# A change to a kernel

A Trainium2 kernel in raw Bass. Each change is traced through the code before it is run; then its result is given, and at the end why.

## The inputs

From the reference program:

~~~python
D_MODEL = 2048
BATCH = 1
SEQ = 256
DEPTH = 1
CTX_LEN = 256
GRID_W = 64
ATTN_HEADS = 8
ATTN_HEAD_DIM = 64
ATTN_VALUE_DIM = 2 * ATTN_HEAD_DIM
ATTN_WIDTH = ATTN_HEADS * ATTN_VALUE_DIM
QK_WIDTH = 2 * ATTN_HEADS * ATTN_HEAD_DIM
ROPE_THETA = 10000.0
Q_BLOCK = 128
POOL_WINDOWS = (2, 4, 8, 16)
POOL_GROUPS = len(POOL_WINDOWS)
POOL_WIDTH = D_MODEL // 2
POOL_GROUP_DIM = POOL_WIDTH // POOL_GROUPS
N_BRANCHES = 2
D_FF = 4 * D_MODEL
EPS = 1e-6
Q_OFF = 0
K_OFF = Q_OFF + QK_WIDTH
V_OFF = K_OFF + QK_WIDTH
P_OFF = V_OFF + ATTN_WIDTH
G_OFF = P_OFF + POOL_WIDTH
IN_WIDTH = G_OFF + N_BRANCHES * D_MODEL
DEPTH_2 = 2
N_MIXERS = 3
HEAD_DIM = 64
ROPE_DIM = HEAD_DIM // 4
ROPE_THETA_2 = 500000.0
NORM_EPS = 1e-5
A_HEADS = D_MODEL // HEAD_DIM
A_KV_HEADS = A_HEADS // 8
A_GROUP = A_HEADS // A_KV_HEADS
A_WIDTH = A_HEADS * HEAD_DIM
A_KV_WIDTH = A_KV_HEADS * HEAD_DIM
A_IN = 2 * A_WIDTH + 2 * A_KV_WIDTH
A_WINDOW = 128
A_QBLOCK = 128
B_HEADS = D_MODEL // HEAD_DIM
def setup_inputs(seed=0):
    out = dict(first_inputs(seed))
    for name, value in second_inputs(seed + 1).items():
        if name != "x":
            out[name + "_2"] = value
    return out
def setup_inputs(seed=0):
    import zlib
    import numpy as np
    out = dict(_drawn_inputs(seed))
    spreads = {}
    factors = {'q_norm_w': 4.414,
     'k_norm_w': 3.638,
     'lambda_q1': 8.0,
     'lambda_q2': 3.935,
     'norm_w_2': 8.0,
     'final_norm_w_2': 2.784,
     'a_sinks_2': 8.0,
     'b_cmp_k_pos_2': 8.0,
     'b_cmp_k_w1_2': 3.632,
     'b_cmp_k_w2_2': 3.637,
     'b_cmp_v_pos_2': 6.603}
    for name, (base, spread) in spreads.items():
        noise = np.random.default_rng([zlib.crc32(name.encode()), seed]).standard_normal(out[name].shape)
        drawn = base * np.exp(spread * noise) if base else spread * noise
        out[name] = __import__('jax').numpy.asarray(drawn.astype(out[name].dtype))
    for name, factor in factors.items():
        out[name] = (out[name] * factor).astype(out[name].dtype)
    return out
~~~

## The kernel

This version passes the check below. Parts that the changes do not touch are left out, as marked.

~~~python
from contextlib import ExitStack
import concourse.bass as bass
import concourse.mybir as mybir
import numpy as np
F32, F32R, I32 = mybir.dt.float32, mybir.dt.float32r, mybir.dt.int32
ACT = mybir.ActivationFunctionType
ALU = mybir.AluOpType
AX = mybir.AxisListType
P = 128
D = 2048
KT = D // P
NW = 512
UK = 4
L = 256
T = L // P
HEADS1, VD = 8, 128
W1 = 1024
EPS1, EPS2 = 1e-6, 1e-5
LAM_INIT = 0.8 - 0.6
HD = 64
KVG = 4
HG = 8
NC = 15
NEG = -1.0e30
# ... lines 25 to 29 left out
UNIT, GROUP = {}, {}
UNITS = _g = 0
for _name, _nu, _ng in PHASES:
    UNIT[_name], GROUP[_name] = UNITS, _g
    UNITS, _g = UNITS + _nu, _g + _ng
FRONT = [("u", 0), ("u", 1), ("k", 0), ("k", 1), ("q", 0), ("q", 1), ("v", 0), ("v", 1)]
FRONT_COLS = {"q": 0, "k": W1, "v": 2 * W1, "u": 3 * W1}
FRONT_CONDITIONS = (1, 1, 2, 2, 2, 0, 0, 0)
FRONT_PRODUCTS = [(b, rows) for b, (name, _) in enumerate(FRONT) for rows in range(2 if name in "kv" else 1)]
CONDITIONS1 = 8
COND = {"front": 0, "att": 32, "up": 64, "wo": 80}
CONDITIONS_FIRST = 8
CONDITIONS_AT = [n for _ in range(3) for n in FRONT_CONDITIONS] + 8 * [0] + 64 * [1]
LOADS = CONDITIONS_FIRST * ["mod"]
for _u in range(UNITS):
# ... lines 45 to 51 stand in the diff
for _name, _nb in BUILDS:
    BUILD[_name] = _b
    _b += _nb
RMS = {"rows": 0, "att1": 1, "mlp": 25, "a": 26, "b": 27, "final": 28}
# ... lines 56 to 64 left out
V_NORM1, V_NORM2, V_NORM_A, V_NORM_B, V_POOL, V_SUBLN, V_KPOS, V_VPOS, V_END = 0, 16, 32, 48, 64, 72, 73, 89, 105
# ... lines 66 to 70 left out
def dit_kernel(nc, a, out):
    ctx = ExitStack()
    sb = lambda n, s, d=F32: ctx.enter_context(nc.sbuf_tensor(n, s, d))
    sem = lambda n: ctx.enter_context(nc.semaphore(n))
    v3 = lambda ap, n: ap.rearrange("p (t n) -> p t n", n=n)
# ... lines 76 to 78 left out
    xhi = sb("xhi", [P, KT, L], F32R)
    xlo = sb("xlo", [P, KT, L], F32R)
# ... lines 81 to 83 left out
    with nc.sbuf_tensor("front", [P, 8192], F32), nc.sbuf_tensor("ghi", [P, KT, L], F32R) as ghi, \
# ... lines 85 to 90 left out
    res, rows, big = arena[:, 0:4096], arena[:, 4096:8192], arena[:, 8192:16384]
    res3, rows3 = v3(res, D), v3(rows, D)
    ident = sb("ident", [P, P])
    cols1 = sb("cols1", [P, P])
    cols2 = sb("cols2", [P, V_END])
# ... lines 96 to 113 left out
    rcos, rsin = v3(big[:, 2816:3200], HD), v3(big[:, 3200:3584], HD)
    posf, ang, angk, invf = (v3(big[:, 3584 + 16 * n:3600 + 16 * n], ROT) for n in range(4))
    scale_ctx, shift_ctx = big[:, 3648:3664], big[:, 3664:3680]
    junk = big[:, 4096:6144]
    qk6 = v3(qkv[:, 0:6144], W1)
    v1 = v3(qkv[:, 6144:10240], W1)
    u_rows = v3(big[:, 6144:8192], W1)
    front_out = {("q", 0): qk6[:, 0:2], ("k", 0): qk6[:, 2:4], ("k", 1): qk6[:, 4:6], ("v", 0): v1[:, 0:2], ("v", 1): v1[:, 2:4],
                 ("u", 0): u_rows}
    gates = v3(big, 2 * D)
    dT = v3(res[:, 2048:4096], L)
# ... lines 125 to 133 stand in the diff
    slab = v3(rows[:, 1024:1792], P)
    slabT = rows[:, 2304:3072]
    orow, osq = v3(rows[:, 3840:4096], VD), rows[:, 3200:3328]
    modrow2 = rows[:, 3328:3840]
    upa, upb = v3(res[:, 0:1024], NW), v3(res[:, 1024:2048], NW)
    yacc = v3(big[:, 0:4096], D)
    ga_b, gm_b = qkv[:, 4096:6144], qkv[:, 6144:8192]
    modrow3 = qkv[:, 8192:8704]
    hid = v3(rows[:, 0:2048], W1)
    q2, z2 = v3(big[:, 0:4096], D), v3(big[:, 4096:8192], D)
# ... lines 144 to 148 left out
    mean_o, rstd_o = silu_c[:, 0, 14:15], silu_c[:, 0, 15:16]
# ... lines 150 to 186 left out
    acc = ctx.enter_context(nc.psum_tensor("acc", [P, 4, NW], F32))
    turn = ctx.enter_context(nc.psum_tensor("turn", [P, 2, NW], F32))
    aux = ctx.enter_context(nc.psum_tensor("aux", [P, 2, NW], F32))
    aux_flat = aux[:, :, :].rearrange("p b n -> p (b n)")
    turn_flat = turn[:, :, :].rearrange("p b n -> p (b n)")
    raw_in = [sem(f"raw_in{i}") for i in range(4)]
    hi_ready, lo_ready = sem("hi_ready"), sem("lo_ready")
    units_used, cond_used, shared_done = sem("units_used"), sem("cond_used"), sem("shared_done")
    acc_freed = sem("acc_freed")
    turned = sem("turned")
    hi_rounded, xt_ready = sem("hi_rounded"), sem("xt_ready")
    act_chain, dve_chain = sem("act_chain"), sem("dve_chain")
    params_in, setup_turned, cols_ready = sem("params_in"), sem("setup_turned"), sem("cols_ready")
    silu_exp, modw_ready = sem("silu_exp"), sem("modw_ready")
    sumsq_ready, mean_ready, rstd_ready = sem("sumsq_ready"), sem("mean_ready"), sem("rstd_ready")
    normed, normed_act = sem("normed"), sem("normed_act")
    modcol_ready, modcol_taken = sem("modcol_ready"), sem("modcol_taken")
    modrow_ready, bias_in, c_in, rows_in = sem("modrow_ready"), sem("bias_in"), sem("c_in"), sem("rows_in")
    cond_ready, lam_done, sin_arg, sin_done = sem("cond_ready"), sem("lam_done"), sem("sin_arg"), sem("sin_done")
    lam_sum, half_set = sem("lam_sum"), sem("half_set")
    pool_in, pooled, pooled_copied = sem("pool_in"), sem("pooled"), sem("pooled_copied")
    slab_ready, slab_turned, slabT_ready = sem("slab_ready"), sem("slab_turned"), sem("slabT_ready")
# ... lines 209 to 214 stand in the diff
    weighted, final_act, final_dve = sem("weighted"), sem("final_act"), sem("final_dve")
    masks_in, roped, dup_ready, norm_set = (sem(n) for n in ("masks_in", "roped", "dup_ready", "norm_set"))
    flat_turned, flat_copied, norm_turned, norm_copied = (sem(n) for n in (
        "flat_turned", "flat_copied", "norm_turned", "norm_copied"))
    scored, topped, sink_set, exped, weighed, summed, round_summed, taken, gate_tanh, o_ready, o_hi = (sem(n) for n in (
        "scored", "topped", "sink_set", "exped", "weighed", "summed", "round_summed", "taken", "gate_tanh", "o_ready", "o_hi"))
    probs_turned = sem("probs_turned0"), sem("probs_turned1")
    probsT_ready = sem("probsT_act"), sem("probsT_dve")
    cmp_scored, cmp_topped, cmp_exped, cmp_weighed, cmp_pT_ready, v_wide_ready = (sem(n) for n in (
        "cmp_scored", "cmp_topped", "cmp_exped", "cmp_weighed", "cmp_pT_ready", "v_wide_ready"))
    cmp_w_in, blk_ready, hid_ready = (sem(n) for n in ("cmp_w_in", "blk_ready", "hid_ready"))
    gelu_x, gelu_arg, gelu_tanh, gelu_done, hT_turned, hT_ready, cmp_out, cmp_stored = (sem(n) for n in (
        "gelu_x", "gelu_arg", "gelu_tanh", "gelu_done", "hT_turned", "hT_ready", "cmp_out", "cmp_stored"))
    gated, fin_in, out_sent = sem("gated"), sem("fin_in"), sem("out_sent")
    def front_destination(p):
        b, rows = FRONT_PRODUCTS[p % 12]
        name, j = FRONT[b]
        return front_out[name, rows][:, :, j * NW:(j + 1) * NW]
    def front_done(eng, p):
        (quarter, n) = divmod(p, 12)
        b, rows = FRONT_PRODUCTS[n]
# ... lines 236 to 238 left out
        else:
            eng.wait_ge(units_used, 2 * (8 * quarter + b) + 2)
    def chained(eng, signal):
        count = [0, 0]
        def link(ins, i=None):
# ... lines 244 to 256 left out
    def _(sp):
        count = {"load": 0, "plain": 0, "mod": 0}
        def load(kind, src, narrow=False):
# ... lines 260 to 269 left out
            sp.dma_start(to, src.rearrange("(k p) n -> p k n", p=P)).then_inc(raw_in[n % 4], 16)
# ... lines 271 to 280 left out
        def load_unit(src, narrow=False):
# ... lines 282 to 297 left out
                c0 = FRONT_COLS[name] + j * NW
                load_unit(a["w_in"][quarter * 512:(quarter + 1) * 512, c0:c0 + NW])
        for h in range(HEADS1):
            for k in range(4):
# ... lines 302 to 308 stand in the diff
                load_unit(a["w_o"][k * 512:(k + 1) * 512, j * NW:(j + 1) * NW])
        for e in range(8):
            for n in range(2):
                for k in range(4):
                    load_unit(a["w_ff1"][k * 512:(k + 1) * 512, e * W1 + n * NW:e * W1 + (n + 1) * NW])
            for n in range(4):
                for k in range(2):
                    load_unit(a["w_ff2"][e * W1 + k * 512:e * W1 + (k + 1) * 512, n * NW:(n + 1) * NW])
        column_blocks(a["a_w_in"], 1, c0=D)
        column_blocks(a["a_w_in"], 4)
        column_blocks(a["a_w_in"], 4, c0=D + 2 * KVG * HD)
# ... lines 320 to 333 left out
    def _(pool):
# ... lines 335 to 352 left out
        for dst, src in small:
            slow = {"allow_slow_non_contiguous": True} if dst.dtype == I32 else {}
            pool.dma_start(dst, src, **slow).then_inc(params_in, 16)
        pool.wait_ge(half_set, 1)
        def root_of_output(n, i=None):
            pool.wait_ge(mean_ready, plus(n + 1, 3, i))
            pool.tensor_tensor(rstd_o, mean_o, neghalf[:, 0:1], ALU.pow).then_inc(rstd_ready, 1)
        def root(n, width, i=None, per=0):
# ... lines 361 to 368 stand in the diff
            root_of_output(RMS["att1"] + 2, h)
            root_of_output(RMS["att1"] + 3, h)
# ... lines 371 to 377 stand in the diff
        pool.wait_ge(acc_freed, GROUP["wo"])
        pool.dma_start(res3, a["x"].rearrange("(t p) n -> p t n", p=P)).then_inc(x_in, 16)
        root(RMS["mlp"], 2)
        pool.wait_ge(xt_ready, BUILD["hidden"])
# ... lines 382 to 410 left out
    def _(act):
# ... lines 412 to 414 left out
        def split_halves(first, n, i=None, per=0, loads=0):
            loads = loads or per
            for k, half in ((h // 2, h % 2) for h in range(first, first + n)):
                if k < UNITS:
# ... lines 419 to 421 left out
                    if k >= 2:
                        act.wait_ge(units_used, plus(2 * k - 3 + half, 2 * per, i))
                    on = slice(half * UK // 2, (half + 1) * UK // 2)
                    act.activation(whi[:, k % 2, on], raw[:, n % 4, on], ACT.Copy).then_inc(hi_ready, 1)
        def split(u, n, i=None, per=0, loads=0):
            split_halves(2 * u, 2 * n, i, per, loads)
        def group_done(last, i=None, per=0):
            act.wait_ge(units_used, plus(2 * last + 2, 2 * per, i))
        def banks(g):
            return acc[:, 2 * (g % 2):2 * (g % 2) + 2, :]
        def build(g, k, dst, scale=None, shift=None, i=None, per=0):
            bank = turn[:, g % 2, :]
            act.wait_ge(turned, plus(g + 1, per, i))
            out2 = dst[:, k:k + 2, :].rearrange("p k n -> p (k n)")
            if scale is None:
                act.activation(out2, bank, ACT.Copy).then_inc(hi_rounded, 1)
            elif shift is None:
                for n in range(2):
                    ins = act.activation(dst[:, k + n, :], bank[:, n * L:(n + 1) * L], ACT.Copy, scale=scale(k + n))
                ins.then_inc(hi_rounded, 1)
            else:
                if g % 8 >= 2:
                    act.wait_ge(xt_ready, g - 1)
                for n in range(2):
                    ins = act.activation(mtmp[:, g % 2, n * L:(n + 1) * L], bank[:, n * L:(n + 1) * L],
                                         ACT.Identity, scale=scale(k + n), bias=shift(k + n))
                link(ins)
                act.activation(out2, mtmp[:, g % 2, :], ACT.Copy).then_inc(hi_rounded, 1)
        act.dma_start(ident[:, :], a["c_ident"]).then_inc(c_in, 16)
# ... lines 451 to 454 left out
        act.activation(cols1[:, :], aux[:, 0, 0:P], ACT.Copy).then_inc(cols_ready, 1)
# ... lines 456 to 458 left out
        for i in range(4):
            if i > 0:
                act.wait_ge(sumsq_ready, i)
            act.activation(junk, arena[:, i * D:(i + 1) * D], ACT.Square, accum_out=lam[:, 4 + i:5 + i]).then_inc(sumsq_ready, 1)
        def copy_front_condition(m):
            act.wait_ge(cond_used, 4 * m + 4)
            act.wait_ge(modcol_ready, 1 + m)
            act.activation(modrow1, aux[:, 0, :], ACT.Copy).then_inc(modrow_ready, 1)
        def front_build(n):
            quarter, rows, pair = n // 4, n // 2 % 2, n % 2
            scale, shift = ((scale_x, shift_x), (scale_ctx, shift_ctx))[rows]
            dst = (xhi[:, 4 * quarter + 2 * pair:4 * quarter + 2 * pair + 2, :], chi[:, 2 * pair:2 * pair + 2, :])[rows]
            act.wait_ge(turned, n + 1)
            act.wait_ge(cond_ready, quarter + 1)
            if n >= 2:
                act.wait_ge(xt_ready, n - 1)
            if rows:
                act.wait_ge(units_used, 16 * quarter)
            for c in range(2):
                kt = 4 * quarter + 2 * pair + c
                ins = act.activation(mtmp[:, n % 2, c * L:(c + 1) * L], turn[:, n % 2, c * L:(c + 1) * L], ACT.Identity,
                                     scale=scale[:, kt:kt + 1], bias=shift[:, kt:kt + 1])
            link(ins)
            act.activation(dst.rearrange("p k n -> p (k n)"), mtmp[:, n % 2, :], ACT.Copy).then_inc(hi_rounded, 1)
        def take_product(p):
            front_done(act, p)
            act.activation(front_destination(p), banks(p), ACT.Copy).then_inc(acc_freed, 1)
        copy_front_condition(0)
        act.wait_ge(setup_turned, 2)
        act.activation(cols2[:, :], turn[:, 0, 0:V_END], ACT.Copy).then_inc(cols_ready, 1)
# ... lines 489 to 493 left out
        for quarter in range(4):
            for b in range(8):
# ... lines 496 to 515 left out
                    act.activation(ropc[:, :, :], angk, ACT.Sin).then_inc(sin_done, 1)
                if quarter == 3 and b in (3, 4):
                    for n in range(2 * (b - 3), 2 * (b - 3) + 2):
                        act.wait_ge(pooled, n + 1)
# ... lines 520 to 526 stand in the diff
                act.wait_ge(max1, plus(t + 1, T, h))
                for c in range(2):
                    ins = act.activation(prob[:, c, :], turn[:, c, :], ACT.Exp, scale=HD ** -0.5,
                                         bias=lam[:, c:c + 1], accum_out=lam[:, 2 + c:3 + c])
                ins.then_inc(exp1, 1)
            def copy_probs(t):
                act.wait_ge(attn_turned, plus(t + 1, T, h))
                act.activation(probT, aux[:, 0, :], ACT.Copy).then_inc(attnT_ready, 1)
            def copy_output(t):
                act.wait_ge(head_out, plus(t + 1, T, h))
# ... lines 537 to 559 stand in the diff
            act.activation(modrow3, aux[:, 0, :], ACT.Copy).then_inc(modrow_ready, 1)
        u0 = UNIT["up"]
        for i in range(4):
            split(u0 + 4 * i + 2, 3)
            copy_condition(i)
            split(u0 + 4 * i + 5, 1)
        for g in range(8):
            build(BUILD["mix"] + g, 2 * g, xhi, lambda k: 0.5)
        def squares(n, group, junk):
            act.wait_ge(acc_freed, group + 1)
            cols = slice(n * NW, (n + 1) * NW)
# ... lines 571 to 578 left out
        act.wait_ge(rstd_ready, RMS["mlp"] + 1)
        for n in range(4):
            cols = slice(n * NW, (n + 1) * NW)
            act.activation(rows3[:, 0, cols], res3[:, 0, cols], ACT.Copy, scale=rstd[:, 0:1]).then_inc(normed_act, 1)
        for g in range(8):
            build(BUILD["mlp"] + g, 2 * g, xhi, lambda k: scale_x[:, k:k + 1], lambda k: shift_x[:, k:k + 1])
        def quarter(e, u0, b0, last=False):
            def relu(n):
                group_done(u0 + 4 * n + 3, e, 16)
                act.activation(hid[:, :, n * NW:(n + 1) * NW], banks(n), ACT.Relu).then_inc(acc_freed, 1)
            def hidden(g):
# ... lines 590 to 618 left out
        def copy_turned(name):
            act.wait_ge(flat_turned, FLAT[name] + 1)
            act.activation(FLAT_TO[name], turn_flat, ACT.Copy).then_inc(flat_copied, 1)
        def copy_norm(n, at):
            act.wait_ge(norm_turned, n + 1)
            act.activation(at["norm"], aux[:, 1, 0:L], ACT.Copy).then_inc(norm_copied, 1)
        u0 = UNIT["a_in"]
        for g in range(5):
# ... lines 627 to 639 left out
            if g == 0:
                act.wait_ge(norm_ready, 1)
                scaled(kv_a, banks(0), ACT.Copy, norm).then_inc(acc_freed, 1)
            else:
                scaled(q2[:, :, (g - 1) * NW:g * NW], banks(g), ACT.Copy, norm_q).then_inc(acc_freed, 1)
        def attention(name):
# ... lines 646 to 663 left out
            def copy_probs(q):
# ... lines 665 to 668 left out
                act.activation(at["probT"][q % 2][:, 0:2 * keys], turn[:, 0, 0:2 * keys], ACT.Copy).then_inc(probsT_ready[0], 1)
            def gate_tanhs(g):
                act.wait_ge(acc_freed, GROUP[at["z"]] + g + 1)
                act.wait_ge(taken, r0 + 2 * g)
                act.activation(at["gate"], at["half"][g], ACT.Tanh).then_inc(gate_tanh, 1)
            def outputs(n):
                g, t = divmod(n, T)
                act.wait_ge(taken, r0 + n + 1)
                act.activation(ghi[:, 4 * g:4 * g + 4, t * P:(t + 1) * P], v3(at["o"][n], P), ACT.Copy).then_inc(o_hi, 1)
# ... lines 678 to 720 left out
        def step(kind, n):
# ... lines 722 to 730 left out
            elif kind == "turn_hidden":
# ... lines 732 to 734 left out
                else:
                    for k in range(2):
                        src = aux[:, 1, k * 60:(k + 1) * 60].rearrange("p (g n) -> p g n", g=KVG)
# ... lines 738 to 771 left out
    def _(dve):
# ... lines 773 to 786 left out
        def banks(g):
            return acc[:, 2 * (g % 2):2 * (g % 2) + 2, :]
        def build(g, k, hi, lo, scale=None, shift=False, i=None, per=0):
            dve.wait_ge(hi_rounded, plus(g + 1, per, i))
            bank = turn[:, g % 2, :]
            flat = lambda x: x[:, k:k + 2, :].rearrange("p k n -> p (k n)")
            if shift:
                dve.tensor_tensor(flat(lo), mtmp[:, g % 2, :], flat(hi).bitcast(F32), ALU.subtract).then_inc(xt_ready, 1)
            elif scale is None:
                dve.tensor_tensor(flat(lo), bank, flat(hi).bitcast(F32), ALU.subtract).then_inc(xt_ready, 1)
            else:
                for n in range(2):
                    ins = dve.scalar_tensor_tensor(lo[:, k + n, :], bank[:, n * L:(n + 1) * L], scale(k + n),
                                                   hi[:, k + n, :].bitcast(F32), ALU.mult, ALU.subtract)
                ins.then_inc(xt_ready, 1)
# ... lines 802 to 805 left out
        def mean_of_blocks(sums, eps):
            dve.wait_ge(sumsq_ready, sums)
            link(dve.tensor_reduce(mean[:, 0:T], sq_part, AX.X, ALU.add))
            dve.tensor_scalar(mean[:, 0:T], mean[:, 0:T], 1.0 / D, eps, ALU.mult, ALU.add).then_inc(mean_ready, 1)
# ... lines 810 to 812 left out
        dve.tensor_scalar(mean[:, 0:4], lam[:, 4:8], 1.0 / D, EPS1, ALU.mult, ALU.add).then_inc(mean_ready, 1)
# ... lines 814 to 818 left out
        def take_front_condition(m):
# ... lines 820 to 822 left out
            dve.tensor_copy(modcol[:, at:at + 8], aux[:, 1, 0:8]).then_inc(modcol_taken, 1)
            if shift:
                k0, k1 = 4 * quarter, 4 * quarter + 4
                dve.wait_ge(modcol_taken, 1 + m + 1)
# ... lines 827 to 833 left out
        def front_build(n):
# ... lines 835 to 838 left out
            dve.tensor_tensor(flat(lo), mtmp[:, n % 2, :], flat(hi).bitcast(F32), ALU.subtract).then_inc(xt_ready, 1)
        def add_product(p):
# ... lines 841 to 843 left out
            dve.tensor_tensor(dst, banks(p), dst, ALU.add).then_inc(acc_freed, 1)
# ... lines 845 to 873 left out
        def mean_squares(h, i):
            src = qk6[:, :, bass.ds(h * P, P)]
# ... lines 876 to 878 left out
        def prepare(h, i, root):
            src = qk6[:, :, bass.ds(h * P, P)]
# ... lines 881 to 897 left out
        for quarter in range(4):
            for b in range(8):
# ... lines 900 to 915 left out
                if quarter == 1 and b == 1:
                    dve.wait_ge(lam_done, 1)
                    link(dve.tensor_tensor(lam[:, 4:5], lam[:, 2:3], lam[:, 3:4], ALU.subtract))
                    link(dve.tensor_scalar(lam[:, 5:6], lam[:, 4:5], LAM_INIT, None, ALU.add))
                if quarter == 3 and b == 5:
                    dve.wait_ge(acc_freed, 12 * quarter + 8)
                    mean_squares(0, None)
# ... lines 923 to 928 stand in the diff
                link(dve.tensor_reduce(lam[:, 0:2], turn[:, :, :], AX.X, ALU.max), i)
                dve.tensor_scalar(lam[:, 0:2], lam[:, 0:2], -(HD ** -0.5), None, ALU.mult).then_inc(max1, 1)
                dve.wait_ge(exp1, 1 + (plus(t + 1, T, h)))
                link(dve.reciprocal(s8[:, 0, 0:2], lam[:, 2:4]), i)
                link(dve.tensor_scalar(prob[:, 1, :], prob[:, 1, :], s8[:, 0, 1:2], lam[:, 5:6], ALU.mult, ALU.mult), i)
                dve.scalar_tensor_tensor(prob[:, 0, :], prob[:, 0, :], s8[:, 0, 0:1], prob[:, 1, :], ALU.mult, ALU.subtract)\
                   .then_inc(attn1, 1)
            def output(t):
                root = RMS["att1"] + (2 if last else 3) + t
                dve.wait_ge(head_sq, 1 + (plus(t + 1, T, h)))
                link(dve.tensor_tensor_reduce(out=osq, in0=orow[:, t, :], in1=orow[:, t, :], scale=1.0, scalar=0.0, op0=ALU.mult,
# ... lines 940 to 947 stand in the diff
                    ins.then_inc(head_done, 1)
            split(u0 + 2, 1, h, 4)
            probabilities(0)
# ... lines 951 to 954 left out
            probabilities(1)
            split(u0 + 4, 1, h, 4)
            output(0)
# ... lines 958 to 963 stand in the diff
            dve.tensor_copy(modcol[:, bass.ds(h * 8, 8)], acc[:, 3, 0:8]).then_inc(modcol_taken, 1)
        with dve.Fori(0, HEADS1 - 1) as h:
            end = looped(14, HEADS1 - 1)
# ... lines 967 to 980 stand in the diff
            part = (ga_b, gm_b)[b // 4][:, (b % 4) * NW:(b % 4 + 1) * NW]
            dve.tensor_tensor(part, aux[:, 1, :], part, ALU.add).then_inc(modcol_taken, 1)
# ... lines 983 to 989 stand in the diff
                return ins
            split(u0 + 2, 2)
            gated_sum(0, upa).then_inc(acc_freed, 1)
# ... lines 993 to 1002 left out
        for n in range(4):
# ... lines 1004 to 1006 left out
            dve.wait_ge(modcol_taken, 1 + CONDITIONS1 + 12 + n)
# ... lines 1008 to 1014 left out
        dve.wait_ge(rstd_ready, RMS["mlp"] + 1)
# ... lines 1016 to 1022 left out
        def quarter(e, u0, g0, b0, s0, last=False):
# ... lines 1024 to 1027 left out
            def hidden(g):
# ... lines 1029 to 1039 left out
            for n in range(4):
# ... lines 1041 to 1050 left out
                dve.tensor_tensor(part, banks(n), part, ALU.add).then_inc(acc_freed, 1)
# ... lines 1052 to 1055 left out
        def norms(n, root):
            dve.wait_ge(sumsq_ready, 4 + 4 * T + T * n)
            dve.tensor_scalar(mean[:, 0:T], lam[:, 6:8], 1.0 / D, EPS2, ALU.mult, ALU.add).then_inc(mean_ready, 1)
# ... lines 1059 to 1082 left out
        def twice(src):
            src = src.rearrange("p t (g d) -> p t g d", g=KVG)
            dve.tensor_copy(kdup[:, :, :, 0:HD], src)
            dve.tensor_copy(kdup[:, :, :, HD:P], src).then_inc(dup_ready, 1)
# ... lines 1087 to 1101 left out
        def attention(name):
# ... lines 1103 to 1107 left out
            def half_gate(g):
                group_done(UNIT[at["z"]] + 4 * g + 3)
                dve.wait_ge(norm_copied, z0 // KVG + 1)
                dve.tensor_tensor(v3(at["half"][g], L), acc[:, 2:4, :].rearrange("p b (c n) -> p (b c) n", c=2),
                                  bc(at["norm"].unsqueeze(1), [P, 4, L]), ALU.mult).then_inc(acc_freed, 1)
# ... lines 1113 to 1115 left out
            def maxima(q):
# ... lines 1117 to 1124 left out
                for c in range(2):
                    for u in range(2):
                        k = 2 * c + u
                        h = g * HG + 4 * i + 2 * u + c
                        dve.tensor_tensor_reduce(out=prob[:, c, u, :], in0=acc[:, c, u * keys:(u + 1) * keys], in1=at["masks"][t],
                                                 scale=-1.0, scalar=sinks[:, h:h + 1] if name == "a" else -3 * NEG, op0=ALU.add,
# ... lines 1131 to 1149 left out
                dve.tensor_copy(at["probT"][q % 2][:, 512:512 + 2 * keys], turn[:, 1, 0:2 * keys]).then_inc(probsT_ready[1], 1)
# ... lines 1151 to 1294 left out
    def _(pe):
        for signal, n in ((modcol_ready, 1), (slab_turned, 1)):
            pe.sem_inc(signal, n)
        def multiply(u, k, k_units, bank0, k_first=0, hi=xhi, lo=xlo, i=None, per=0, tiles=range(UK), used=True):
            for kk in tiles:
# ... lines 1300 to 1310 left out
                if kk % 2 == 1 and used:
                    mm.then_inc(units_used, 1)
# ... lines 1313 to 1320 left out
        def condition(c, k, bank, i=None, per=0, loads=0):
# ... lines 1322 to 1332 left out
        def front_columns(m):
            pe.wait_ge(modrow_ready, m + 1)
            pe.wait_ge(modcol_taken, 1 + m)
# ... lines 1336 to 1338 left out
        def front_rows(n):
            quarter, src, pair = n // 4, (res3, rows3)[n // 2 % 2], n % 2
            if n >= 2:
                pe.wait_ge(xt_ready, n - 1)
# ... lines 1343 to 1346 left out
            mm.then_inc(turned, 1)
        def turn_rows(name, src, pairs=range(8), i=None, per=0, ready=None):
            for g in pairs:
                n = (BUILD[name] if name in BUILD else name) + g
                if ready is not None:
                    ready(g)
                if n >= 2:
                    pe.wait_ge(xt_ready, plus(n - 1, per, i))
                for k in range(2):
                    for t in range(T):
                        mm = pe.transpose(turn[:, n % 2, k * L + t * P:k * L + (t + 1) * P],
                                          src[:, t, (2 * g + k) * P:(2 * g + k + 1) * P], ident[:, :])
                mm.then_inc(turned, 1)
        def built(name, i=None, per=0):
            return lambda k: pe.wait_ge(xt_ready, plus(BUILD[name] + 2 * k + 2, per, i))
        def first_group(name, build, src, hi=xhi, lo=xlo, ready=None):
# ... lines 1363 to 1381 left out
        pe.transpose(aux[:, 0, 0:P], vec1, ident[:, :]).then_inc(setup_turned, 1)
# ... lines 1383 to 1387 left out
        pe.transpose(turn[:, 0, 0:V_END], vec2[0:V_END, :], ident[0:V_END, 0:V_END]).then_inc(setup_turned, 1)
# ... lines 1389 to 1396 left out
        for p, (quarter, (b, rows)) in enumerate((q, x) for q in range(4) for x in FRONT_PRODUCTS):
# ... lines 1398 to 1400 left out
            for part in range(2):
                pe.wait_ge(xt_ready, 4 * quarter + 2 * rows + part + 1)
# ... lines 1403 to 1408 left out
            if quarter < 3:
# ... lines 1410 to 1412 left out
                if rows == shared:
# ... lines 1414 to 1418 left out
            elif rows == shared and b in (3, 4):
                pe.wait_ge(pool_in, 16)
                pe.wait_ge(acc_freed, 12 * quarter + 2)
                for n in range(2 * (b - 3), 2 * (b - 3) + 2):
# ... lines 1423 to 1429 stand in the diff
                            mm = pe.matmul(turn[:, n % 2, c * L:(c + 1) * L], u_rows[:, t, s * P:(s + 1) * P], band[:, t, s // 2, :],
                                           start=t == 0, stop=t == T - 1)
# ... lines 1432 to 1438 stand in the diff
                multiply(u0 + k, k, 4, 0, i=h, per=4)
                condition(COND["att"] + k, k, acc[:, 2, :], h, 4, 8)
            def scores(t):
                pe.wait_ge(exp1, 1 + (plus(t, T, h)))
                for c in range(2):
                    on = slice(c * HD, (c + 1) * HD)
                    mm = pe.matmul(turn[:, c, :], slabT[on, t * P:(t + 1) * P], slabT[on, 256:768], start=True, stop=True)
                mm.then_inc(scores1, 1)
            def turn_probs(t):
                pe.wait_ge(attn1, plus(t + 1, T, h))
                for k in range(4):
                    mm = pe.transpose(aux[:, 0, k * P:(k + 1) * P], prob[:, 0, k * P:(k + 1) * P], ident[:, :])
                mm.then_inc(attn_turned, 1)
            def output(t):
# ... lines 1453 to 1459 stand in the diff
            pe.wait_ge(head_sq, 1 + (2 * h))
            for s in range(6):
                mm = pe.transpose(aux_flat[:, s * P:(s + 1) * P], slab[:, s, :], ident[:, :])
            mm.then_inc(slab_turned, 1)
# ... lines 1464 to 1471 stand in the diff
            turn_probs(1)
            fill(3)
# ... lines 1474 to 1495 stand in the diff
            if k == 0:
                pe.wait_ge(modrow_ready, CONDITIONS1 + 8 + b)
            condition(COND["up"] + 4 * b + k, k, aux[:, 0, :])
        def spread_condition(b):
            pe.wait_ge(modrow_ready, CONDITIONS1 + 8 + b + 1)
            pe.wait_ge(modcol_taken, 1 + CONDITIONS1 + 8 + b)
            pe.matmul(aux[:, 1, :], sel[:, 0:P], modrow3, start=True, stop=True).then_inc(modcol_ready, 1)
        for i in range(4):
# ... lines 1504 to 1512 stand in the diff
        turn_rows("mix", rows3, range(4))
        for n in range(4):
            pe.wait_ge(acc_freed, g0 + n - 1)
            for k in range(4):
                if n == 0:
                    built("mix")(k)
                for kk in range(UK):
                    multiply(u0 + 4 * n + k, k, 4, 2 * ((g0 + n) % 2), tiles=(kk,))
                    if n == 0 and k == 0:
                        turn_rows("mix", rows3, (4 + kk,))
# ... lines 1523 to 1531 left out
        def quarter(e, u0, g0, b0, s0, first=False, last=False):
            def hidden(pairs):
# ... lines 1534 to 1545 left out
            pe.wait_ge(xt_ready, plus(b0 + 2, 4, e))
# ... lines 1547 to 1550 left out
            pe.wait_ge(xt_ready, plus(b0 + 4, 4, e))
            multiply(u0 + 9, 1, 2, 0, 0, hhi, hlo, e, 16)
            for n in range(1, 4):
                pe.wait_ge(acc_freed, plus(g0 + 1 + n, 6, e))
                for k in range(2):
                    multiply(u0 + 8 + 2 * n + k, k, 2, 2 * (n % 2), 0, hhi, hlo, e, 16)
                    if last and k == 0:
                        turn_rows("a", res3, (2 * n - 2, 2 * n - 1), ready=lambda g: pe.wait_ge(res_done, g // 2 + 1))
# ... lines 1559 to 1579 left out
        for g in range(5):
            pe.wait_ge(acc_freed, g0 + g - 1)
            for k in range(4):
# ... lines 1583 to 1585 left out
                if g == 0 and k == 0:
                    turn_rows("a", res3, (6, 7), ready=lambda g: pe.wait_ge(res_done, 4))
# ... lines 1588 to 1592 left out
        def multiply_gate(u, k, tiles):
            for kk in tiles:
# ... lines 1595 to 1605 left out
                if kk % 2 == 1:
                    mm.then_inc(units_used, 1)
# ... lines 1608 to 1735 left out
        through = lambda g: pe.wait_ge(acc_freed, GROUP["a_out"] + g // 2 + 1)
# ... lines 1737 to 1877 left out
~~~

## The check

Each version is built for the chip and then run in the instruction-level simulator with its race detector on. The run must end, and the outputs must be finite and agree with the reference within bounds. A version can fail by a data race, a semaphore race, a deadlock, NaN or inf, wrong values, a read of memory that it has not written, or a refusal by the build. The simulator fills memory that was never written with NaN and refuses most reads of bytes that still belong to an earlier tile.

## Change 1, to the kernel above

~~~diff
--- before.py
+++ after.py
@@ -45,7 +45,7 @@
     LOADS += ["plain"] + (CONDITIONS_AT[_u - 2] * ["mod"] if 2 <= _u < len(CONDITIONS_AT) + 2 else [])
 LOAD_OF_UNIT = [n for n, kind in enumerate(LOADS) if kind == "plain"]
 LOAD_OF_COND = [n for n, kind in enumerate(LOADS) if kind == "mod"]
-BUILDS = [("front", 16), ("heads", 4), ("pool", 4), ("mix", 8), ("mlp", 8), ("hidden", 32),
+BUILDS = [("front", 16), ("mix", 8), ("mlp", 8), ("hidden", 32),
           ("a", 8), ("b", 8)]
 BUILD = {}
 _b = 0
@@ -125,9 +125,9 @@
     cflat = sb("cflat", [P, 2 * KT + 30])
     cvec = cflat[:, 0:2 * KT].rearrange("p (k c) -> p k c", c=2)
     band = rows[:, 2048:4096].rearrange("p (s g n) -> p s g n", s=2, g=4)
-    poolw = rows[:, 2048:4096].rearrange("p (g c n) -> p g c n", g=4, c=2)
+    poolw = big[:, 6144:8192].rearrange("p (g c n) -> p g c n", g=4, c=2)
     cosw, sinw = v3(tab[:, 0:384], HD), v3(tab[:, 384:768], HD)
-    heads = v3(res[:, 0:2048], W1)
+    heads = v3(res[:, 0:2048], L)
     prob = v3(rows[:, 0:1024], NW)
     probT = rows[:, 1792:2304]
     slab2 = v3(rows[:, 0:768], P)
@@ -209,6 +209,8 @@
     scores1, max1, exp1, attn1 = sem("scores1"), sem("max1"), sem("exp1"), sem("attn1")
     attn_turned, attnT_ready, head_out, head_done = sem("attn_turned"), sem("attnT_ready"), sem("head_out"), sem("head_done")
     head_sq = sem("head_sq")
+    y_done, y_ready, head_turned, headT_ready, up_hi, up_ready = (sem(n) for n in (
+        "y_done", "y_ready", "head_turned", "headT_ready", "up_hi", "up_ready"))
     x_in, squared, res_done, norm_ready = (sem(n) for n in ("x_in", "squared", "res_done", "norm_ready"))
     zeroed, q_roped, sinks_set = sem("zeroed"), sem("q_roped"), sem("sinks_set")
     gT_ready, gates_turned = sem("gT_ready"), sem("gates_turned")
@@ -302,7 +304,7 @@
                 load_unit(a["w_in"][k * 512:(k + 1) * 512, 2 * D + h * NW:2 * D + (h + 1) * NW])
         for j in range(4):
             for k in range(4):
-                up = (a["w_a_up"], a["w_b_up"])[k // 2]
+                up = (a["w_b_up"], a["w_a_up"])[k // 2]
                 load_unit(up[(k % 2) * 512:(k % 2 + 1) * 512, j * NW:(j + 1) * NW])
         for j in range(4):
             for k in range(4):
@@ -361,8 +363,10 @@
             pool.wait_ge(mean_ready, plus(n + 1, per, i))
             pool.tensor_tensor(rstd[:, 0:width], mean[:, 0:width], neghalf[:, 0:width], ALU.pow).then_inc(rstd_ready, 1)
         root(RMS["rows"], 4)
-        pool.wait_ge(turned, BUILD["heads"])
+        pool.wait_ge(turned, BUILD["mix"])
         pool.dma_start(band, a["c_band"]).then_inc(pool_in, 16)
+        pool.wait_ge(pooled, 4)
+        pool.dma_start(poolw, a["pool_w"].rearrange("g (c p) n -> p g c n", p=P)).then_inc(pool_in, 16)
         root(RMS["att1"], 12)
         with pool.Fori(0, HEADS1 - 1) as h:
             root(RMS["att1"] + 1, 12, h, 3)
@@ -371,7 +375,6 @@
         root_of_output(RMS["att1"] + 22)
         root_of_output(RMS["att1"] + 23)
         pool.wait_ge(modcol_taken, 1 + CONDITIONS1 + 8)
-        pool.dma_start(poolw, a["pool_w"].rearrange("g (c p) n -> p g c n", p=P)).then_inc(pool_in, 16)
         pool.dma_start(ga_b, a["b_mod"][2 * D:3 * D].partition_broadcast(P)).then_inc(bias_in, 16)
         pool.dma_start(gm_b, a["b_mod"][5 * D:6 * D].partition_broadcast(P)).then_inc(bias_in, 16)
         pool.dma_start(tab[:, 0:672], a["c_masks"]).then_inc(masks_in, 16)
@@ -520,7 +523,24 @@
                         act.activation(dT[:, 2 * n:2 * n + 2, :].rearrange("p k n -> p (k n)"), turn[:, n % 2, :], ACT.Copy)\
                            .then_inc(pooled_copied, 1)
         u0, g0 = UNIT["att"], GROUP["att"]
-        with act.Fori(0, HEADS1) as h:
+        def copy_pool(g):
+            act.wait_ge(y_done, g + 1)
+            for d in range(2):
+                ins = act.activation(dT[:, 2 * g + d, :], acc[:, 3, d * L:(d + 1) * L], ACT.Copy,
+                                     scale=cols2[:, V_POOL + 2 * g + d:V_POOL + 2 * g + d + 1])
+            ins.then_inc(y_ready, 1)
+        def copy_head(h):
+            act.wait_ge(head_turned, h + 1)
+            act.activation(heads[:, h, :], aux[:, 1, 256:512], ACT.Copy, scale=cols2[:, V_SUBLN:V_SUBLN + 1]).then_inc(headT_ready, 1)
+        def round_up(g):
+            src = dT[:, 2 * g:2 * g + 2, :] if g < 4 else heads[:, 2 * g - 8:2 * g - 6, :]
+            act.wait_ge(units_used, 2 * (UNIT["up"] - 4 + 2 * (g // 4) + 1) + 2)
+            if g < 4:
+                act.wait_ge(y_ready, g + 1)
+            else:
+                act.wait_ge(headT_ready, 2 * g - 6)
+            act.activation(xhi[:, 2 * g:2 * g + 2, :], src, ACT.Copy).then_inc(up_hi, 1)
+        for h in range(HEADS1):
             act.wait_ge(slab_turned, 1 + (h + 1))
             act.activation(slabT, aux_flat[:, 0:768], ACT.Copy).then_inc(slabT_ready, 1)
             def exponentials(t):
@@ -537,23 +557,30 @@
                 act.activation(orow[:, t, :], aux[:, 1, 0:VD], ACT.Copy).then_inc(head_sq, 1)
             split(u0 + 2, 1, h, 4, 8)
             exponentials(0)
+            if h < 4:
+                copy_pool(h)
             split(u0 + 3, 1, h, 4, 8)
             copy_probs(0)
+            if h:
+                copy_head(h - 1)
             exponentials(1)
             split(u0 + 4, 1, h, 4, 8)
             copy_output(0)
             copy_probs(1)
+            if h == HEADS1 - 1:
+                for g in range(4):
+                    round_up(g)
             group_done(u0 + 3, h, 4)
-            act.activation(gates[:, :, bass.ds(h * NW, NW)], banks(0), ACT.Tanh, scale=0.5).then_inc(acc_freed, 1)
+            act.activation(gates[:, :, h * NW:(h + 1) * NW], banks(0), ACT.Tanh, scale=0.5).then_inc(acc_freed, 1)
             act.wait_ge(modcol_ready, 1 + plus(CONDITIONS1, 1, h))
             act.wait_ge(cond_used, plus(COND["att"] + 4, 4, h))
             act.activation(modrow2, acc[:, 2, :], ACT.Copy).then_inc(modrow_ready, 1)
+            copy_output(1)
             split(u0 + 5, 1, h, 4, 8)
-            copy_output(1)
-        for g in range(4):
-            build(BUILD["heads"] + g, 2 * g, xhi, lambda k: cols2[:, V_SUBLN:V_SUBLN + 1])
-        for g in range(4):
-            build(BUILD["pool"] + g, 8 + 2 * g, xhi, lambda k: cols2[:, V_POOL + k - 8:V_POOL + k - 7])
+        for g in range(4, 7):
+            round_up(g)
+        copy_head(7)
+        round_up(7)
         def copy_condition(b):
             act.wait_ge(cond_used, COND["up"] + 4 * b + 4)
             act.wait_ge(modcol_ready, 1 + CONDITIONS1 + 8 + b)
@@ -923,6 +950,10 @@
                 if quarter == 3 and b == 6:
                     prepare(0, None, RMS["att1"] + 1)
         u0 = UNIT["att"]
+        def low_up(g):
+            dve.wait_ge(up_hi, g + 1)
+            src = dT[:, 2 * g:2 * g + 2, :] if g < 4 else heads[:, 2 * g - 8:2 * g - 6, :]
+            dve.tensor_tensor(xlo[:, 2 * g:2 * g + 2, :], src, xhi[:, 2 * g:2 * g + 2, :].bitcast(F32), ALU.subtract).then_inc(up_ready, 1)
         def head(h, i, last=False):
             def probabilities(t):
                 dve.wait_ge(scores1, plus(t + 1, T, h))
@@ -940,8 +971,7 @@
                                               op1=ALU.add, accum_out=mean_o), i)
                 dve.tensor_scalar(mean_o, mean_o, 1.0 / VD, EPS1, ALU.mult, ALU.add).then_inc(mean_ready, 1)
                 dve.wait_ge(rstd_ready, plus(root, 3, h))
-                ins = dve.tensor_scalar(heads[:, t, bass.ds(h * VD, VD)], orow[:, t, :], rstd_o, 1.0 - LAM_INIT,
-                                        ALU.mult, ALU.mult)
+                ins = dve.tensor_scalar(orow[:, t, :], orow[:, t, :], rstd_o, 1.0 - LAM_INIT, ALU.mult, ALU.mult)
                 if t == 0:
                     link(ins, i)
                 else:
@@ -958,6 +988,9 @@
             dve.wait_ge(attn_turned, plus(2, T, h))
             if not last:
                 prepare(h + 1, i, plus(RMS["att1"] + 2, 3, h))
+            else:
+                for g in range(4):
+                    low_up(g)
             split(u0 + 5, 1, h, 4)
             output(1)
             dve.wait_ge(modcol_ready, 1 + plus(CONDITIONS1 + 1, 1, h))
@@ -967,14 +1000,13 @@
             head(h, h)
             end()
         head(HEADS1 - 1, None, last=True)
-        for g in range(4):
-            build(BUILD["heads"] + g, 2 * g, xhi, xlo, lambda k: cols2[:, V_SUBLN:V_SUBLN + 1])
-        for g in range(4):
-            build(BUILD["pool"] + g, 8 + 2 * g, xhi, xlo, lambda k: cols2[:, V_POOL + k - 8:V_POOL + k - 7])
+        for g in range(4, 7):
+            low_up(g)
         dve.wait_ge(modcol_taken, 1 + CONDITIONS1 + 8)
         link(dve.tensor_tensor(scale_x[:, :], mc[:, 0, 16:32], cols1[:, 64:80], ALU.add))
         link(dve.scalar_tensor_tensor(scale_x[:, :], scale_x[:, :], 1.0, cols2[:, V_NORM2:V_NORM2 + KT], ALU.add, ALU.mult))
         dve.tensor_tensor(shift_x[:, :], mc[:, 0, 0:16], cols1[:, 48:64], ALU.add).then_inc(cond_ready, 1)
+        low_up(7)
         dve.wait_ge(bias_in, 32)
         def add_condition(b):
             dve.wait_ge(modcol_ready, 1 + CONDITIONS1 + 8 + b + 1)
@@ -983,7 +1015,7 @@
         for i in range(4):
             u0 = UNIT["up"] + 4 * i
             cols = slice(i * NW, (i + 1) * NW)
-            ga = (slice(i * NW, (i + 1) * NW), slice(D + i * NW, D + (i + 1) * NW))
+            ga = (slice(D + i * NW, D + (i + 1) * NW), slice(i * NW, (i + 1) * NW))
             def gated_sum(n, dst):
                 for t in range(T):
                     ins = dve.scalar_tensor_tensor(dst[:, t, :], gates[:, t, ga[n]], 1.0, acc[:, 2 * n + t, :], ALU.add, ALU.mult)
@@ -1423,7 +1455,7 @@
                     if n >= 2:
                         pe.wait_ge(pooled_copied, n - 1)
                     else:
-                        pe.wait_ge(xt_ready, BUILD["heads"])
+                        pe.wait_ge(xt_ready, BUILD["mix"])
                     for c in range(2):
                         s = 2 * n + c
                         for t in range(T):
@@ -1432,7 +1464,23 @@
                     mm.then_inc(pooled, 1)
         pe.wait_ge(pooled_copied, 4)
         u0, g0 = UNIT["att"], GROUP["att"]
-        with pe.Fori(0, HEADS1) as h:
+        def turn_head(h):
+            pe.wait_ge(head_done, h + 1)
+            if h:
+                pe.wait_ge(headT_ready, h)
+            for t in range(T):
+                mm = pe.transpose(aux[:, 1, 256 + t * P:256 + (t + 1) * P], orow[:, t, :], ident[:, :])
+            mm.then_inc(head_turned, 1)
+        def pool_product(g):
+            if g == 0:
+                pe.wait_ge(pool_in, 32)
+            pe.wait_ge(modcol_taken, 1 + CONDITIONS1 + g)
+            for d in range(2):
+                for c in range(2):
+                    mm = pe.matmul(acc[:, 3, d * L:(d + 1) * L], poolw[:, g, c, d * P:(d + 1) * P], dT[:, 2 * g + c, :],
+                                   start=c == 0, stop=c == 1)
+            mm.then_inc(y_done, 1)
+        for h in range(HEADS1):
             def fill(k):
                 if k == 0:
                     pe.wait_ge(acc_freed, plus(g0, 1, h))
@@ -1453,7 +1501,7 @@
                 pe.wait_ge(attnT_ready, plus(t + 1, T, h))
                 pe.wait_ge(head_sq, 1 + plus(t, T, h))
                 for k in range(4):
-                    mm = pe.matmul(aux[:, 1, 0:VD], probT[:, k * P:(k + 1) * P], v1[:, k, bass.ds(h * VD, VD)],
+                    mm = pe.matmul(aux[:, 1, 0:VD], probT[:, k * P:(k + 1) * P], v1[:, k, h * VD:(h + 1) * VD],
                                    start=k == 0, stop=k == 3)
                 mm.then_inc(head_out, 1)
             pe.wait_ge(slab_ready, h + 1)
@@ -1464,8 +1512,12 @@
             fill(0)
             pe.wait_ge(slabT_ready, h + 1)
             scores(0)
+            if h < 4:
+                pool_product(h)
             fill(1)
             turn_probs(0)
+            if h:
+                turn_head(h - 1)
             scores(1)
             fill(2)
             output(0)
@@ -1474,22 +1526,12 @@
             output(1)
             pe.wait_ge(modrow_ready, plus(CONDITIONS1 + 1, 1, h))
             pe.wait_ge(modcol_taken, 1 + plus(CONDITIONS1, 1, h))
+            if h < 4:
+                pe.wait_ge(y_ready, h + 1)
             for s in range(4):
                 mm = pe.matmul(acc[:, 3, 2 * s:2 * s + 2], modrow2[:, s * P:(s + 1) * P], sel[:, P:P + 2],
                                start=True, stop=True)
             mm.then_inc(modcol_ready, 1)
-        pe.wait_ge(head_done, HEADS1)
-        turn_rows("heads", heads, range(4))
-        pe.wait_ge(pool_in, 32)
-        for g in range(4):
-            n = BUILD["pool"] + g
-            pe.wait_ge(xt_ready, n - 1)
-            for d in range(2):
-                for c in range(2):
-                    mm = pe.matmul(turn[:, n % 2, d * L:(d + 1) * L], poolw[:, g, c, d * P:(d + 1) * P],
-                                   dT[:, 2 * g + c, :], start=c == 0, stop=c == 1)
-            mm.then_inc(turned, 1)
-        pe.wait_ge(xt_ready, BUILD["mix"])
         pe.wait_ge(acc_freed, GROUP["up"])
         u0, g0 = UNIT["up"], GROUP["up"]
         def condition_of_sum(b, k):
@@ -1504,9 +1546,13 @@
             for k in range(4):
                 if k % 2 == 0:
                     pe.wait_ge(acc_freed, g0 + 2 * i + k // 2 - 1)
+                if i == 0:
+                    pe.wait_ge(up_ready, 2 * k + 2)
                 multiply(u0 + 4 * i + k, k % 2, 2, 2 * (k // 2), 8 * (k // 2))
                 if i > 0 and k == 0:
                     spread_condition(i - 1)
+                if i == 0 and k == 0:
+                    turn_head(HEADS1 - 1)
                 condition_of_sum(i, k)
         pe.wait_ge(acc_freed, GROUP["wo"])
         u0, g0 = UNIT["wo"], GROUP["wo"]
~~~

### Trace

1. The diff, hunk by hunk.
- `BUILDS`: drops heads and pool, so `BUILD["mix"]` is 16 and `mlp` is 24.
- `poolw` moves to `big[:, 6144:8192]`. `heads` becomes eight tiles of 256 in `res[:, 0:2048]`.
- Six semaphores are added: `y_done`, `y_ready`, `head_turned`, `headT_ready`, `up_hi`, `up_ready`.
- SP: `w_b_up` is loaded before `w_a_up`.
- Pool: `poolw` is loaded after `pooled` 4.
- ACT: `copy_pool`, `copy_head` and `round_up` are added, the loop is unrolled, and `copy_output(1)` moves ahead of the last split.
- DVE: `low_up` is added, `orow` is scaled in place, and `ga` is swapped.
- PE: `turn_head` uses aux bank 1 columns 256:512, and `pool_product` uses acc bank 3. The old turn phase goes, and `up_ready` waits are added.

2. Build numbering. The old `BUILD["heads"]` was 16, and `BUILD["mix"]` is now 16, so the pool, band and PE waits keep their value. The first mix turn is n=16 and waits `xt_ready` 15, which the front gives. `mlp` starts at 24, and `g % 8 >= 2` still restarts there since 24 % 8 = 0. The `hidden` count becomes 32, again a multiple of 8.

3. Does the `poolw` DMA overwrite live bytes? Its target is exactly `u_rows`. PE reads `u_rows` in the four pooled products, and `pool.wait_ge(pooled, 4)` stands before the DMA. The DMA now precedes `root(RMS["att1"], 12)`. PE reaches `pooled` 4 at quarter 3, b=3,4, and DVE first needs that root at b=5,6, so no cycle forms. PE waits `pool_in` 32 before the first read, and its wait for 16 was met before the second DMA could be issued.

4. `gates` spans all of `big`. Head h writes `big[4096+512h : 4608+512h]` for t=1. Head 4 is the first to reach 6144, and its tanh follows `group_done` of head 4. PE performed `pool_product(3)` one head earlier, so those reads are over.

5. `pool_product(g)` writes acc bank 3, whose last reader is DVE's `modcol` copy. At g=0 the wait is `modcol_taken` 9, at g=3 it is 12, and one increment comes per head. ACT waits `y_done` g+1, then overwrites the `dT` tiles that PE has finished reading. The condition transpose into bank 3 waits `y_ready` h+1. For d=1, `start` clears bits after the d=0 group is complete, which is harmless. `multiply` uses acc banks 0 and 1 and `condition` uses bank 2, so they are apart. Operands are legal: PE reads SBUF, and ACT reads PSUM and writes SBUF.

6. `orow` lifetime. `turn_head(h-1)` waits `head_done` h. `copy_output(0)` of head h writes `orow[:, 0]` only after `head_out`, whose matmul follows `turn_head` on PE, and matmuls complete in program order. The in-place scaling at t=0 is linked, and at t=1 it carries `head_done`. Values: each transpose gives tile h with rows of head h, scaled by `V_SUBLN`. That matches `w_a_up` rows 128h.

7. The up phase. `round_up(0..3)` waits for units up-4 and up-3, which read x tiles 0 to 7; g=4..7 waits for unit up-1. `headT_ready` thresholds are 2, 4, 6, 8. DVE `low_up` gives `up_ready` 1 to 8. PE waits 2, 4, 6, 8 before k=0..3, and tiles 8-11 at k=2 are groups 4 and 5. `turn_head(7)` comes after k=0 and before k=3 needs group 7, so ACT and DVE can proceed. No cycle is found.

8. `upa` and `upb` lie over the `heads` bytes. DVE writes them after `low_up(7)`, which waited `up_hi` 8, so ACT's reads are finished. The weight swap, tile order and `ga` swap agree: accumulator pair 0 is the pool branch with gate columns D onwards. The lines that combine the two sums are left out.

9. aux bank 1 within head h. `turn_head(h-1)` writes columns 256:512 and increments `head_turned`. Bank 1's earlier readers are closed: `slabT` by `slabT_ready` h+1, the prior `copy_output(1)` through `head_done`, and the prior `copy_head` by `headT_ready`. ACT then reads columns 256:512 in `copy_head(h-1)`. The next PE write to bank 1 is `output(0)`, columns 0:128, after `scores(1)` and `fill(2)`. Does anything make that write wait for ACT's read?

10. Take h=1. ACT's order is split u0+2, exponentials(0), `copy_pool(1)`, split u0+3, `copy_probs(0)` (`attnT_ready` becomes 3), `copy_head(0)`, exponentials(1). PE's `output(0)` waits `attnT_ready` 3, given before `copy_head(0)`, and `head_sq` 3, given in head 0. `scores(1)` waits `exp1` 4, from exponentials(0). Neither covers the read.

11. Could `fill(2)` close it? It uses unit u0+2, split on ACT before exponentials(0). Its condition load follows the plain load of u0+4. Loads rotate over four raw slots and there are two per unit, so that plain load reuses the slot of u0+2, also freed early. The bodies of `condition` and `load` are partly left out, but the slot arithmetic reaches no ACT work after `copy_head`. `headT_ready` h is waited only at the next `turn_head`, one head too late.

12. Consequence. PE may write bank 1 in all quadrants while ACT reads the same bank and quadrants. The bytes differ, 0:128 against 256:512. The Trainium skill's PSUM page says disjoint columns of one bank still collide and that bank × quadrant must be guarded. Time usually separates the two, since `fill(2)` is long, but that is not an ordering. Later bank 1 writes are safe: `output(1)` waits `attnT_ready` 2h+2, issued by ACT after `copy_head`, and the next slab transposes wait a later `head_sq`. `spread_condition(0)` waits a `modrow_ready` that follows `copy_head(7)`.

13. Weighing. Deadlock, values and the reused bytes all close. The one open place is `output(0)` against `copy_head(h-1)` in aux bank 1 for h=1..7. It is a missing order rather than a certain overlap, so a detector that compares only bytes or only real times would let it pass. The forecast is a PSUM bank conflict, first met in head 1.

Verdict before the run: it fails with a data race (chance of passing: 45 in 100).

### Result

The version failed with a data race.

~~~text
PsumBankConflict: PSUM bank conflict (core 0): PE WRITE(aux) and the earlier Activation READ(aux) both use PSUM bank 7, partitions 0-31, and nothing orders them: the earlier instruction is Activation instruction #186 and engine PE is only synchronized with Activation instructions through #185.
Prior Instruction I-1490 : ACT Activation wait:S[head_turned]>=1 out=[dt.float32@arena_set:[[16384, 128], [1, 256]]] in=[dt.float32@aux_set+768:[[1024, 128], [1, 256]], 0, dt.float32@cols2_set+72:[[105, 128], [1, 1]], 0] func=ActivationFunctionType.Copy  update:S[headT_ready]++1
Current Instruction I-8549 :  PE Matmult wait:S[head_sq]>=3 out=[dt.float32@aux_set+512:[[1024, 128], [1, 128]]] in=[dt.float32@qkv_set+6272:[[10240, 128], [1, 128]], dt.float32@arena_set+5888:[[16384, 128], [1, 128]]] start_tensor_calc=True stop_tensor_calc=False tile_size=(128, 128) tile_position=(0, 0) 
~~~

## Trying a fix

Steps 9 to 12 found this. Activation #186 is `copy_head(0)`, reading `aux` bank 1, columns 256:512; the Matmult waiting `head_sq` 3 is head 1's `output(0)`. PE must wait for `headT_ready` h before that write; the wait in the next `turn_head` comes too late.

~~~diff
--- before.py
+++ after.py
@@ -1501,4 +1501,6 @@
                 pe.wait_ge(attnT_ready, plus(t + 1, T, h))
                 pe.wait_ge(head_sq, 1 + plus(t, T, h))
+                if h and t == 0:
+                    pe.wait_ge(headT_ready, h)
                 for k in range(4):
                     mm = pe.matmul(aux[:, 1, 0:VD], probT[:, k * P:(k + 1) * P], v1[:, k, h * VD:(h + 1) * VD],
~~~

In heads 1 to 7 `copy_head(h - 1)` is the increment that brings `headT_ready` to h, so its read ends before `output(0)` writes the bank. No cycle appears: ACT's work up to that copy needs only `turn_head(h - 1)`, `turn_probs(0)` and `fill(1)`, all earlier on PE. The next increment needs a later `turn_head`. The remaining risk is a second fault in later heads or the up phase, which this run never reached. Chance of passing: 82 in 100.

The patched version passed the check.

The run confirms that the ordered version passes the check; the patched version was not run on a chip. The patch cures the fault and gives up only an overlap that the bank rule forbids. "needs only" in the forecast is false: ACT also needs `scores(0)`, DVE's `max1` and, for h < 4, `pool_product(h)`; none waits for `output(0)`. The waits of SP's loads and parts of DVE's head are in lines left out, so that no cycle remains rests on the passing run. Moving `copy_head(h - 1)` before `copy_probs(0)` is another place, untested.

## Why change 1 failed

The deciding rule is on the Trainium skill's PSUM page: two engines on one bank and quadrant collide even at disjoint columns. Before the change, `slabT_ready` covered the `slabT` copy's read of this bank and `head_sq` covered `copy_output`'s; heads were turned in `turn` after the loop. On a chip an overlap raises `PSUM_COLLISION` and corrupts reads. Whether the two would overlap in time was not measured.

The trace in hindsight. The forecast of a bank conflict first met in head 1 was right. Steps 9, 10 and 12 decided it and hold, except that "Time usually separates the two" in step 12 is a guess that nothing measured. Step 5 is wrong for g=0: the front's condition copies read `aux`, and acc bank 3 was last read when a front product was taken out of it. The wait for `acc_freed` in `fill(0)` orders that read before `pool_product(0)`; the `modcol` copy is the last reader for g=1 to 3. Step 11 leaned on partly left-out bodies of `condition` and `load` to rule out an order through `fill(2)`; the message confirms that there is none. Step 13 doubted whether a detector would object to disjoint columns without a timed overlap, and the result settles that it does. The patched version, with only one wait added, also supports the closures in steps 3 to 8 as far as the check goes.

To carry over. When a transpose and its copy are slotted into spare columns of a PSUM bank that another loop stage writes, check that every later access by another engine to that bank, in the quadrants that the copy reads, is ordered after the new copy. The copy's own semaphore or a signal attached to a later compute instruction of ACT can give that order; a signal that ACT issues before the copy cannot.
